# A change to a kernel

A Trainium2 kernel in Tile. Each change is traced through the code before it is run; then its result is given, and at the end why.

## The inputs

From the reference program:

~~~python
D_MODEL = 1024
BATCH = 1
SEQ = 2048
DEPTH = 1
DEC_BATCH = 8
DEC_SEQ = 4
PAST_LEN = 8192
PAGE_SIZE = 128
HG_HEADS = 4
HG_DK = 128
HG_DV = 128
HG_FWIDTH = HG_HEADS * HG_DK
HG_WIDTH = HG_HEADS * HG_DV
HG_CHUNK = 64
N_Q = 8
N_KV = 2
HEAD_DIM = 64
GROUP = N_Q // N_KV
WINDOW = 128
ROT_DIM = HEAD_DIM // 4
ROPE_THETA = 500000.0
SWA_WIDTH = N_Q * HEAD_DIM
D_FF = 4 * D_MODEL
EPS = 1e-6
NEG_INF = -1e30
IN_SPLITS = (HG_FWIDTH, HG_FWIDTH, HG_WIDTH, HG_WIDTH, SWA_WIDTH, N_KV * HEAD_DIM, N_KV * HEAD_DIM, D_MODEL, D_MODEL)
D_IN = sum(IN_SPLITS)
kernel_name = "hgrn2_swa_sink_gated_hybrid_step"
_drawn_inputs = setup_inputs
def setup_inputs(seed: int = 0) -> dict:
    key = jax.random.key(seed)
    ks = jax.random.split(key, 18)
    f32 = jnp.float32
    wb = min(WINDOW, PAST_LEN)
    nrm = lambda k, s, sc: jax.random.normal(k, s, f32) * sc
    return {
        "x_prompt": nrm(ks[0], (BATCH, SEQ, D_MODEL), 1.0),
        "x_sample": nrm(ks[1], (DEC_BATCH, DEC_SEQ, D_MODEL), 1.0),
        "cache_swa_k": nrm(ks[2], (DEPTH, DEC_BATCH, wb, N_KV, HEAD_DIM), 1.0),
        "cache_swa_v": nrm(ks[3], (DEPTH, DEC_BATCH, wb, N_KV, HEAD_DIM), 1.0),
        "state_hgrn": nrm(ks[4], (DEPTH, DEC_BATCH, HG_HEADS, HG_DK, HG_DV), 0.3),
        "w_in": nrm(ks[5], (DEPTH, D_MODEL, D_IN), D_MODEL ** -0.5),
        "hgrn_lb_logits": nrm(ks[6], (DEPTH + 1, HG_FWIDTH), 0.5),
        "hgrn_norm_w": 1.0 + nrm(ks[7], (DEPTH, HG_HEADS, HG_DV), 0.02),
        "sinks": nrm(ks[8], (DEPTH, N_Q), 1.0),
        "w_up_a": nrm(ks[9], (DEPTH, HG_WIDTH, D_MODEL), HG_WIDTH ** -0.5),
        "w_up_b": nrm(ks[10], (DEPTH, SWA_WIDTH, D_MODEL), SWA_WIDTH ** -0.5),
        "w_o": nrm(ks[11], (DEPTH, D_MODEL, D_MODEL), D_MODEL ** -0.5),
        "norm1_w": 1.0 + nrm(ks[12], (DEPTH, D_MODEL), 0.02),
        "norm2_w": 1.0 + nrm(ks[13], (DEPTH, D_MODEL), 0.02),
        "w_ff1": nrm(ks[14], (DEPTH, D_MODEL, D_FF), D_MODEL ** -0.5),
        "w_ff2": nrm(ks[15], (DEPTH, D_FF, D_MODEL), D_FF ** -0.5),
        "normf_w": 1.0 + nrm(ks[16], (D_MODEL,), 0.02),
    }
def setup_inputs(seed=0):
    import zlib
    import numpy as np
    out = dict(_drawn_inputs(seed))
    spreads = {}
    factors = {'hgrn_norm_w': 21.727,
     'sinks': 200.0,
     'norm2_w': 8.612,
     'normf_w': 23.457,
     'w_up_b': 5.098}
    for name, (base, spread) in spreads.items():
        noise = np.random.default_rng([zlib.crc32(name.encode()), seed]).standard_normal(out[name].shape)
        drawn = base * np.exp(spread * noise) if base else spread * noise
        out[name] = __import__('jax').numpy.asarray(drawn.astype(out[name].dtype))
    for name, factor in factors.items():
        out[name] = (out[name] * factor).astype(out[name].dtype)
    return out
~~~

## The kernel

This version passes the check below. Parts that the changes do not touch are left out, as marked.

~~~python
from contextlib import ExitStack
import concourse.bass as bass
import concourse.tile as tile
from concourse import mybir
from concourse._compat import with_exitstack
F32 = mybir.dt.float32
F32R = mybir.dt.float32r
BF16 = mybir.dt.bfloat16
U8 = mybir.dt.uint8
AF = mybir.ActivationFunctionType
ALU = mybir.AluOpType
AX = mybir.AxisListType
PSUM = bass.MemoryType.PSUM
P = 128
D = 1024
KD = D // P
HH = 4
# ... lines 18 to 28 left out
NS = DB * DS
BT = 512
GC = 256
C_HQ, C_HF, C_HI, C_HG, C_SQ, C_GA, C_GB = 0, 512, 1024, 1536, 2048, 2816, 3840
# ... lines 33 to 42 left out
):
# ... lines 44 to 51 left out
    nsb = nblk // 2
    OPW = 8 * TM
    cp = ctx.enter_context(tc.tile_pool(name="cp", bufs=1))
    big = ctx.enter_context(tc.tile_pool(name="big", bufs=1))
    cm_ctx = ExitStack()
    wp = ctx.enter_context(tc.tile_pool(name="wp", bufs=1))
    pp = ctx.enter_context(tc.tile_pool(name="pp", bufs=1, space=PSUM))
    cm = cm_ctx.enter_context(tc.tile_pool(name="cm", bufs=1, reuse_waits="tile"))
    def op(slot, dt, name):
        return big.tile([P, OPW], dt, tag=f"o{slot}", name=name)
    def wtile(dt, name):
        return wp.tile([P, 1024], dt, tag="w", bufs=12, name=name)
    def psum(tag, bufs, name):
        return pp.tile([P, 512], F32, tag=tag, bufs=bufs, name=name)
    def mm_ps(name):
        return psum("mm", 2, name)
    def tp_ps(name):
        return psum("tp", 2, name)
    def hg_ps(name):
# ... lines 71 to 78 left out
    def small(name, n, bufs=4):
# ... lines 80 to 82 left out
    n1c, n2c, l0, l1, nfc = cols[:, 0:8], cols[:, 8:16], cols[:, 16:20], cols[:, 20:24], cols[:, 28:36]
# ... lines 84 to 104 left out
    st = cm.tile([P, HH, P], F32, name="state")
# ... lines 106 to 110 left out
        for (p0, p1, src) in parts:
# ... lines 112 to 118 left out
    def split_in(hi, lo):
        nc.scalar.copy(hi, F(lo))
        nc.vector.tensor_tensor(lo, F(lo), F(hi), ALU.subtract)
    def unit_rows(w, k0, a, c0, nc_, name):
        src = w[k0 * P:(k0 + a) * P, c0:c0 + nc_].rearrange("(k p) c -> p k c", p=P)
        return unit([(0, P, src)], a, name)
    def gemm_T(ps, n, wts, acts, t0):
        nk = len(wts)
        for k in range(nk):
            wh, wl = wts[k]
# ... lines 129 to 134 left out
    def gemm_N(ps, n, wts, acts, r0, nr):
        nk = len(wts)
        for k in range(nk):
            wh, wl = wts[k]
# ... lines 139 to 144 left out
    def gemm_NK(w, c0, outs, acts, name, hook=None):
        for i in range(KD // 2):
            uh, ul = unit_rows(w, 2 * i, 2, c0, 512, f"{name}{i}")
            for (ps, r0, nr) in outs:
# ... lines 149 to 154 left out
                    nc.tensor.matmul(ps[0:nr], ll, uh[:, kk, :], start=False, stop=(k == KD - 1))
            if hook is not None:
                hook(i)
    def rstd_of(dst, ssq, n):
        nc.gpsimd.tensor_scalar(dst, ssq, 1.0 / n, EPS, ALU.mult, ALU.add)
        w = dst.shape[1]
        nc.gpsimd.tensor_tensor(dst, dst, negh[0:dst.shape[0]].broadcast_to([dst.shape[0], w]), ALU.pow)
    def sum_sq(dst, src, n, junk=None):
        if junk is None:
# ... lines 164 to 183 stand in the diff
            nc.scalar.copy(dst[:, t0:t0 + ln], rb)
    def rstd_row(dst, sq, n, tmp, name):
        rs = tmp("ns", f"rs_{name}")[0:WT[n], 0:n // WT[n]]
        stat(rs, sq, n, name)
        spread(dst, rs, n, name)
    class Norm:
        def __init__(u, tmp, n, w, name):
            u.tmp, u.n, u.w, u.N, u.acc = tmp, n, w, name, None
        def add(u, x, eng=nc.gpsimd):
            if u.acc is None:
                u.acc = u.tmp("na", f"na_{u.N}")[:, 0:u.n]
                nc.scalar.activation(u.acc, x, AF.Square)
            else:
                q = u.tmp("nq", f"nq_{u.N}")[:, 0:u.n]
                nc.scalar.activation(q, x, AF.Square)
                eng.tensor_tensor(u.acc, u.acc, q, ALU.add)
        def end(u):
            rstd_row(u.acc, u.acc, u.n, u.tmp, u.N)
        def scale(u, k, x):
            nc.vector.scalar_tensor_tensor(x, x, u.w[:, k:k + 1], u.acc, ALU.mult, ALU.mult)
    def split_out(dh, dl, src):
        nc.scalar.copy(dh, src)
        nc.vector.tensor_tensor(dl, src, F(dh), ALU.subtract)
    def prod(ps, wv, av, k0, t0, n, first, last=True):
        for k in range(4):
# ... lines 209 to 212 left out
            nc.tensor.matmul(ps, wl, ah, start=False, stop=(last and k == 3), skip_group_check=not first)
    tt = nc.vector.tensor_tensor
    class Wpair:
        def __init__(u, N, n, src, wt):
            u.N, u.n, u.src, u.wt, u.ops = f"{N}_{n}", n, src, wt, {}
        def done(u, name, raw):
            v = (u.wt if name in ("T3", "T4") else wtile)(F32R, f"w1{name}_{u.N}").rearrange("p (s k c) -> p s k c", s=2, k=4)
            split_out(v[:, 0], v[:, 1], raw)
            u.ops[name] = v
        def early(u):
            v = wtile(F32, f"w1r0_{u.N}").rearrange("p (s k c) -> p s k c", s=2, k=4)
            for kh in range(2):
                nc.sync.dma_start(v[:, kh], u.src(u.n, kh)[:, 0:P].rearrange("(k p) c -> p k c", p=P))
                u.done(f"B{kh + 1}1", v[:, kh])
        def rest(u):
            b = []
            for kh in range(2):
                v = wtile(F32, f"w1r{kh + 1}_{u.N}").rearrange("p (k c) -> p k c", k=4)
# ... lines 231 to 247 left out
    class Unit:
        def __init__(u, idx, w, t0, ln, A, st, fin):
            u.n, u.w, u.t0, u.ln, u.N = w.n, w.ops, t0, ln, f"{w.N}_{t0}"
            u.free = False
            u.ring, u.pair, u.A, u.st_, u.fin = (mm_ps, tp_ps)[idx // 2 % 2], w, A, st, fin
        def st(u, name):
            return u.st_(u.ln, f"{name}_{u.N}")
        def mm(u, ps, wn, an, first):
            prod(ps, u.w[wn], u.A[an], 0, u.t0, u.ln, first, True)
        def snap(u, name):
            x = u.st(name)
            if u.p1 is None:
                nc.scalar.copy(x, u.pB)
            else:
                tt(x, u.pB, u.p1, ALU.add)
            return x
        def a(u, chain=True):
            pB = (u.ring if chain else sw_ps)("fB_" + u.N)[:, 0:u.ln]
# ... lines 266 to 270 left out
            u.c11 = s1 if chain else u.st("c11")
            pC = hg_ps("fC_" + u.N)[:, 0:u.ln]
            u.mm(pC, "B21", "A12", True)
            tt(u.c11, pC, s1, ALU.add)
            u.fin(u, "c11", u.c11)
        def b(u):
            first = u.pB is None
            if first:
                u.pB = u.ring("fB2_" + u.N)[:, 0:u.ln]
            u.mm(u.pB, "T2", "S2", first)
            u.c12 = u.snap("c12")
            u.pD = sw_ps("fD_" + u.N)[:, 0:u.ln]
            u.mm(u.pD, "T1", "S1", True)
            if u.free:
                u.pB, u.p1, u.c21 = u.ring("fB3_" + u.N)[:, 0:u.ln], u.c12, u.st("c21")
            u.mm(u.pB, "T3", "S3", u.free)
            u.c22 = u.snap("c22")
            if u.free:
                tt(u.c21, u.pB, u.c12, ALU.add)
            tt(u.c22, u.pD, u.c22, ALU.add)
            u.fin(u, "c22", u.c22)
        def c(u):
            if u.free:
                u.pB = u.ring("fB4_" + u.N)[:, 0:u.ln]
            u.mm(u.pB, "T4", "A22", u.free)
            if u.free:
                tt(u.c21, u.pB, u.c21, ALU.add)
            else:
                u.c21 = u.st("c21") if u.p1 is None else u.snap("c21")
            u.fin(u, "c21", u.c21, u.pB if u.p1 is None else None)
# ... lines 301 to 307 stand in the diff
        if free:
            units[-1].free, units[-1].ring = True, mm_ps
        for i in range(ahead):
            if i % nch == 0:
                units[i].pair.early()
            units[i].a(i < 4)
            early(i)
        for i, u in enumerate(units):
            if i % nch == 0:
                u.pair.rest()
            if i >= ahead:
                u.a(not u.free)
            if i:
                units[i - 1].c()
# ... lines 322 to 327 stand in the diff
    def geometry(bi):
        smp = bi == nblk - 1
        ns = NS if smp else 0
        T = bt + ns
        if T > 256:
            h0 = ns + bt // 2
            halves = [(0, h0), (h0, T - h0)]
        else:
            halves = [(0, T)]
        segs = halves if T > 512 else [(0, T)]
        tiles = ([("s", 0, NS, -1)] if smp else []) + [("p", ns + c * P, P, c) for c in range(ncb)]
        return smp, ns, T, segs, halves, tiles
    def start_T(bi):
        T = geometry(bi)[2]
        return [op(g, F32R, f"hT{g}_b{bi}")[:, 0:8 * T].rearrange("p (s k t) -> p s k t", s=2, k=4) for g in range(2)]
    Ths = [bt + geometry(2 * b + 1)[1] // 2 for b in range(nsb)]
    off = [2 * bt * b for b in range(nsb)]
    hraw = [tc.dram_tile([KD * P, 2 * Ths[b]], F32, name=f"hraw{b}") for b in range(nsb)]
    x1d = [tc.dram_tile([KD * P, 2 * Ths[b]], F32, name=f"x1d{b}") for b in range(nsb)]
    h2d = [tc.dram_tile([KD * P, 2 * Ths[b]], F32, name=f"h2d{b}") for b in range(nsb)]
    sd = [{n: tc.dram_tile([4 * P, Ths[b]], F32, name=f"d{n}_{b}") for n in ("S1", "S2", "S3", "S4")} for b in range(nsb)]
    NZ = HH + 2 * KD
    zd = [tc.dram_tile([NZ * P, 2 * Ths[b]], F32, name=f"z{b}") for b in range(nsb)]
    zqk = [tc.dram_tile([bt, 768], F32, name=f"zqk{b}") for b in range(nsb)]
    def opT(b, slot, name):
        return op(slot, F32R, f"{name}_{b}")[:, 0:8 * Ths[b]].rearrange("p (s k t) -> p s k t", s=2, k=4)
    def lo_(v):
        return F(v)[:, 1]
    def kmaj(x, r0, nk, c0, n):
        return x[r0 * P:(r0 + nk) * P, c0:c0 + n].rearrange("(k p) t -> p k t", p=P)
    hT_next = [opT(0, g, "hT") for g in range(2)]
    wk_ctx = ExitStack()
    wk = wk_ctx.enter_context(tc.tile_pool(name="wk0", bufs=1, reuse_waits="tile"))
    na_bufs = 2
    def wk_tmp(tag, name):
        if tag == "ns":
            return small(name, 8)
        return wk.tile([P, TM], F32, tag=tag, bufs=(na_bufs if tag == "na" else 1), name=name) if tag == "na" or na_bufs == 3 else t2(name)
    def norm_x(x, k, rb):
        nc.vector.scalar_tensor_tensor(x, x, n1c[:, k:k + 1], rb, ALU.mult, ALU.mult)
    def raw8(slot, n, name):
        return op(slot, F32, name)[:, 0:KD * n].rearrange("p (k t) -> p k t", k=KD)
    def split_k(v, k, x):
        split_out(v[k // 4][:, 0, k % 4], v[k // 4][:, 1, k % 4], x)
    x0, sq0 = raw8(6, bt, "x0"), raw8(5, bt, "sq0")
# ... lines 373 to 395 left out
    nc.vector.tensor_scalar(hn5, cols[:, 24:28], 0.5, None, ALU.mult)
    snk = cm.tile([P, NQ], F32, name="snk")
    nc.gpsimd.dma_start(snk, sinks[0].partition_broadcast(P))
    NP = DFF // P // 2
    wT = {o: tc.dram_tile([NP * P, 512], F32, name=f"w2_{o}") for o in ("T1", "T2", "T3", "T4")}
    def w2_sums(i):
        r0, r1 = t4(f"ws{i}0"), t4(f"ws{i}1")
        for kh, r in enumerate((r0, r1)):
# ... lines 404 to 406 left out
        tt(t3, b22, b12, ALU.subtract)
        tt(b12, b12, b11, ALU.subtract)
        tt(b22, b22, b12, ALU.subtract)
        tt(b21, b21, b22, ALU.subtract)
# ... lines 411 to 413 left out
    def sum_next():
        if sums:
            w2_sums(sums.pop(0))
    class Stat:
        def __init__(u, c0, n, name):
            u.c0, u.n, u.N = c0, n, name
            u.rs = cm.tile([P, 8], F32, name=f"rs_{name}")[0:WT[n], 0:n // WT[n]]
            u.todo = [lambda: u.load(0)] + [lambda k=k: [u.add(), u.load(k)] for k in range(1, KD)] + [lambda: [u.add(), stat(u.rs, u.acc, u.n, u.N)]]
        def load(u, k):
            u.x = wk.tile([P, TM], F32, tag="nx", bufs=2, name=f"nx_{u.N}{k}")[:, 0:u.n]
            nc.sync.dma_start(u.x, xT[k * P:(k + 1) * P, u.c0:u.c0 + u.n])
            if k == 0:
                u.acc = None
        def add(u):
            nc.scalar.activation(u.x if u.acc is not None else u.first(), u.x, AF.Square)
            if u.acc is None:
                u.acc = u.a
            else:
                tt(u.acc, u.acc, u.x, ALU.add)
        def first(u):
            u.a = wk_tmp("na", f"na_{u.N}")[:, 0:u.n]
            return u.a
    stats = {"h1": Stat(bt, bt, "h1")}
    for o in range(2):
        stats[f"z{o}"] = Stat(off[1] + o * Ths[1], Ths[1], f"z{o}")
    side = {0: [[f] for f in stats["h1"].todo], 1: [[f, g] for f, g in zip(stats["z0"].todo, [None] + stats["z1"].todo)] + [[None, stats["z1"].todo[-1]]]}
    def side_next(b):
        if side.get(b):
# ... lines 442 to 447 stand in the diff
        Th = Ths[b]
        for x, (r0, c0) in zip(r, ((0, 0), (4, 0), (0, Th), (4, Th))):
            nc.sync.dma_start(x, h2d[b][(r0 + k) * P:(r0 + k + 1) * P, c0:c0 + Th])
        a11, a12, a21, a22, s1, s2 = r
        if v is not None:
            split_k(v, k, a11)
            split_k(v, 4 + k, a12)
        tt(s1, a21, a22, ALU.add)
        tt(s2, s1, a11, ALU.subtract)
        tt(a21, a11, a21, ALU.subtract)
        tt(a12, a12, s2, ALU.subtract)
        for n, x in (("S2", s2), ("S1", s1), ("S3", a21), ("S4", a12)):
            nc.gpsimd.dma_start(sd[b][n][k * P:(k + 1) * P, :], x)
    def op_load(b, v, x, r0, c0, now=True):
        out = []
        for k in range(0, 4, 2):
            nc.gpsimd.dma_start(lo_(v)[:, k:k + 2], kmaj(x, r0 + k, 2, c0, Ths[b]))
            out.append(lambda k=k: split_in(v[:, 0, k:k + 2], v[:, 1, k:k + 2]))
            if now:
                out.pop()()
        return out
    def ff_src(b, nm):
        return {"A11": (h2d[b], 0, 0), "A12": (h2d[b], 4, 0), "A22": (h2d[b], 4, Ths[b])}.get(nm) or (sd[b][nm], 0, 0)
    zS4 = tc.dram_tile([4 * P, Ths[-1]], F32, name="zS4")
    ff_ops = {}
    for bi in range(nblk):
        smp, ns, T, segs, halves, tiles = geometry(bi)
        B = f"b{bi}"
        def pieces(s0_, n):
# ... lines 477 to 481 left out
            else:
                out.append(("p", 0, n, s0_ - ns))
            return out
        odd = bi % 2 == 1
        sb = bi // 2
        hT_cur = hT_next
        chunks = chunks_of(Ths[sb])
# ... lines 489 to 525 left out
        def colN(c0, name, fn, hook=None):
            us = [unit_rows(w_in, 4 * i, 4, c0, 256, f"{name}{i}") for i in range(2)]
            wts = [(us[k // 4][0][:, k % 4, :], us[k // 4][1][:, k % 4, :]) for k in range(KD)]
# ... lines 529 to 534 left out
        def colN512(c0, name, fn, hook=None):
            rings = [mm_ps, mm_ps, hg_ps, hg_ps, sw_ps]
# ... lines 537 to 618 left out
        if zs and not odd:
            stage = [wk.tile([P, 768], F32, tag="stg", bufs=4, name=f"stg{c}") for c in range(ncb)]
            def st_skv(ps, kind, c, nr):
                nc.scalar.copy(stage[c][:, 512:768], ps)
            def st_sq(ps, kind, c, nr):
                nc.scalar.activation(qk_out(stage[c][:, 0:512]), qk_in(ps), AF.Copy, scale=HD ** -0.5)
                nc.scalar.dma_start(zqk[sb][c * P:(c + 1) * P, :], stage[c])
            colN(C_SQ + 512, f"skv{B}", st_skv)
            while late:
                late.pop(0)()
            colN512(C_SQ, f"sq{B}", st_sq)
            Th = Ths[sb]
            r0, r1 = z_half
            A = {"A11": hT_cur[0], "A12": hT_cur[1], "S1": opT(sb, 2, "zS1"), "S2": opT(sb, 3, "zS2"), "S3": opT(sb, 6, "zS3")}
            for k in range(4):
                a11, a12, a21, a22 = r0[:, k], r0[:, 4 + k], r1[:, k], r1[:, 4 + k]
                s1, s2 = (wk.tile([P, Th], F32, tag="zs", bufs=4, name=f"z{g}{k}") for g in ("s1", "s2"))
                tt(s1, a21, a22, ALU.add)
                tt(s2, s1, a11, ALU.subtract)
                tt(a21, a11, a21, ALU.subtract)
                tt(a12, a12, s2, ALU.subtract)
                nc.gpsimd.dma_start(zS4[k * P:(k + 1) * P, :], a12)
                for n, x in (("S2", s2), ("S1", s1), ("S3", a21)):
                    split_out(A[n][:, 0, k], A[n][:, 1, k], x)
            A["A22"] = opT(sb, 5, "zA22")
            op_load(sb, A["A22"], hraw[sb], 4, Th)
            A["S4"] = opT(sb, 4, "zS4")
            op_load(sb, A["S4"], zS4, 0, 0)
            wk_ctx.close()
            with tc.tile_pool(name=f"zp{sb}", bufs=1, reuse_waits="tile") as zp:
                def z_fin(u, blk, x, ps=None):
                    o, nh = int(blk[1]) - 1, int(blk[2]) - 1
                    zi = 2 * u.n + nh
                    if zi >= HH:
                        nc.scalar.activation(x, x if ps is None else ps, AF.Tanh, scale=0.5)
                    elif ps is not None:
                        nc.scalar.copy(x, ps)
                    q = nc.scalar if zi >= HH else nc.gpsimd
                    c0 = o * Th + u.t0
                    q.dma_start(zd[sb][zi * P:(zi + 1) * P, c0:c0 + u.ln], x)
                def z_src(n, kh):
                    zi = 2 * n
                    c0 = C_HQ + zi * P if zi < HH else (C_GB + (zi - HH) * P if zi < HH + KD else C_GA + (zi - HH - KD) * P)
                    return w_in[kh * 4 * P:(kh + 1) * 4 * P, c0:c0 + 2 * P]
# ... lines 663 to 669 stand in the diff
            na_bufs = 1
        z0 = bt if odd else 0
        (qW, kW, fW, aW), (qS, kS, fS, aS), aflat, SV, qT, vN, qkv = lay()
        if smp:
            vS = wk.tile([NS, 512], F32, tag="vS", name="vS")
        if smp and zs:
            nc.gpsimd.dma_start(qS, zd[sb][0:HH * P, z0:z0 + NS].rearrange("(h p) t -> p h t", p=P))
        def ev_sq(ps, kind, c, nr):
            ti = c if kind == "p" else ncb
            nc.scalar.activation(qk_out(qkv[0:nr, ti, 0:512]), qk_in(ps), AF.Copy, scale=HD ** -0.5)
        def ev_skv(ps, kind, c, nr):
            ti = c if kind == "p" else ncb
            nc.scalar.copy(qkv[0:nr, ti, 512:768], ps)
        if not zs:
            colN512(C_HI, f"hi{B}", ev_v)
            while late:
                late.pop(0)()
            for h in range(HH):
                colT(C_HQ, h, f"hq{B}{h}", ev_q)
        if odd or not zs:
            colN512(C_SQ, f"sq{B}", ev_sq)
            while late:
                late.pop(0)()
# ... lines 693 to 697 left out
        def rotary_T(ti, nr, rr, r0, name):
            v = qkv[0:nr, ti, 0:640].rearrange("p (h d) -> p h d", d=HD)
            x16, xa, xb = v[:, :, 0:16], v[:, :, 0:8], v[:, :, 8:16]
            cc = rr[0:nr, 0:16].unsqueeze(1).broadcast_to([nr, 10, 16])
            sa = rr[0:nr, 16:24].unsqueeze(1).broadcast_to([nr, 10, 8])
            sb = rr[0:nr, 24:32].unsqueeze(1).broadcast_to([nr, 10, 8])
            r1 = small("r1_" + name, 160, 1)[0:nr].rearrange("p (h d) -> p h d", d=16)
            nc.gpsimd.tensor_tensor(r1[:, :, 0:8], xb, sa, ALU.mult)
            nc.gpsimd.tensor_tensor(r1[:, :, 8:16], xa, sb, ALU.mult)
            nc.gpsimd.tensor_tensor(x16, x16, cc, ALU.mult)
            nc.gpsimd.tensor_tensor(x16, x16, r1, ALU.add)
            tp = tp_ps("qT_" + name)
            for g in range(G):
                nc.tensor.transpose(tp[:, g * P:g * P + nr], qkv[0:nr, ti, g * P:(g + 1) * P], ident[0:nr, 0:nr])
            nc.scalar.copy(qT[:, :, r0:r0 + nr], tp.rearrange("p (g t) -> p g t", g=G)[:, :, 0:nr])
            tk = tp_ps("kT_" + name)
            nc.tensor.transpose(tk[:, 0:nr], qkv[0:nr, ti, 512:640], ident[0:nr, 0:nr])
            kt = wk.tile([P, P], F32, tag="kt", bufs=4, name="kt_" + name)
# ... lines 716 to 788 left out
        def swa_scores(c):
            cg = bi * ncb + c
            r0 = ns + c * P
            N = f"{B}c{c}"
# ... lines 793 to 831 left out
        def swa_values(c):
            cg = bi * ncb + c
            r0 = ns + c * P
            N = f"{B}c{c}"
# ... lines 836 to 886 left out
        def hgrn_out(ops, nr, name):
# ... lines 888 to 890 left out
            rs = small("ors_" + name, 4)
# ... lines 892 to 911 left out
        for c in range(ncb):
            cg = bi * ncb + c
            N = f"{B}o{c}"
# ... lines 915 to 971 left out
        def gate(c0, j, uu, acts, dst, z):
            js = slice((j % 2) * P, (j % 2 + 1) * P)
# ... lines 974 to 1017 left out
        if odd:
            wk_ctx.close()
            wk_ctx = ExitStack()
            wk = wk_ctx.enter_context(tc.tile_pool(name=f"wo{sb}", bufs=1, reuse_waits="tile"))
# ... lines 1022 to 1024 left out
        c0 = z0
# ... lines 1026 to 1028 left out
        todo = []
        if last_b:
            def get(nm, slot):
                ff_ops[nm] = opT(0, slot, nm)
                op_load(0, ff_ops[nm], *ff_src(0, nm))
            ff_ops = {}
# ... lines 1035 to 1053 left out
        else:
            Tn = Ths[sb + 1]
            hT_next = [opT(sb + 1, g, "hT") for g in range(2)]
            z_half = [raw8(4 + g, Tn, f"zh{g}") for g in range(2)]
            half = []
            for o, xr in enumerate(z_half):
                rbz = wk_tmp("na", f"rb_z{o}")[:, 0:Tn]
                def loads(o=o, xr=xr):
                    for k in range(0, KD, 2):
                        nc.sync.dma_start(xr[:, k:k + 2], kmaj(xT, k, 2, off[sb + 1] + o * Tn, Tn))
# ... lines 1064 to 1070 left out
                half.append((loads, lambda o=o, rbz=rbz: spread(rbz, stats[f"z{o}"].rs, Tn, f"z{o}"), fin1))
            (ld0, rb0_, fin0), (ld1, rb1_, fin1_) = half
            todo += [ld0, rb0_, lambda: [ld1(), fin0(0)], lambda: [rb1_(), fin0(4)], lambda: fin1_(0), lambda: fin1_(4)]
        n2 = Norm(wk_tmp, T, n2c, f"f{B}")
        rings = (sw_ps, mm_ps, hg_ps)
        for n in range(0, KD, 2):
            uo = [unit_rows(w_o, 4 * kh, 4, n * P, 2 * P, f"wo{B}{n}{kh}") for kh in range(2)]
            ps = [[rings[j % 3](f"wo{B}{j}_{t0}")[:, 0:ln] for (t0, ln) in segs] for j in (n, n + 1)]
# ... lines 1079 to 1086 left out
            for j in range(2):
                for i, (t0, ln) in enumerate(segs):
                    xo = x1[:, n + j, t0:t0 + ln]
                    nc.vector.scalar_tensor_tensor(xo, ps[j][i], 0.5, xo, ALU.mult, ALU.add)
                n2.add(x1[:, n + j], nc.vector if last_b else nc.gpsimd)
                nc.gpsimd.dma_start(x1d[sb][(n + j) * P:(n + j + 1) * P, z0:z0 + T], x1[:, n + j])
                if todo:
                    todo.pop(0)()
        while todo:
            todo.pop(0)()
        def h2_out(n2=n2, x1=x1, sb=sb, z0=z0, T=T):
            n2.end()
            for k in range(KD):
                n2.scale(k, x1[:, k])
                nc.gpsimd.dma_start(h2d[sb][k * P:(k + 1) * P, z0:z0 + T], x1[:, k])
        late.append(h2_out)
# ... lines 1103 to 1108 stand in the diff
        Th = Ths[sb]
        chunks = chunks_of(Th)
        def opv(slot, name):
            return op(slot, F32R, f"{name}_{sb}")[:, 0:8 * Th].rearrange("p (s k t) -> p s k t", s=2, k=4)
        NP = DFF // P // 2
        KG = NP // 4
# ... lines 1115 to 1128 stand in the diff
                if blk == "c21":
                    nc.scalar.activation(x, x if ps is None else ps, AF.Relu)
                    nc.scalar.activation(x, x, AF.Square)
                else:
                    relu2(x)
                if blk != "c12":
                    return
                s1, s2, s3, s4 = u.st("s1"), u.st("s2"), u.c21, u.st("s4")
                tt(s1, u.c21, u.c22, ALU.add)
                tt(s3, u.c11, u.c21, ALU.subtract)
                tt(s2, s1, u.c11, ALU.subtract)
                tt(s4, u.c12, s2, ALU.subtract)
                for o, y_ in (("A11", u.c11), ("A12", u.c12), ("A22", u.c22), ("S1", s1), ("S2", s2), ("S3", s3), ("S4", s4)):
                    nc.gpsimd.dma_start(us[o][u.n // 4][u.n % 4 * P:(u.n % 4 + 1) * P, u.t0:u.t0 + u.ln], y_)
# ... lines 1143 to 1162 stand in the diff
                    return x.rearrange("p (k c) -> p k c", k=nk)
                def load(o, x):
                    if o[0] == "T":
                        src = wT[o][r0:r0 + nk * P, cs].rearrange("(k p) c -> p k c", p=P)
                    else:
                        kh, nh = int(o[1]) - 1, int(o[2]) - 1
                        src = w2.rearrange("(k h p) c -> h p k c", h=2, p=P)[kh, :, k0:k0 + nk, nh * 512 + c0:nh * 512 + c0 + nc_]
                    nc.sync.dma_start(v3(x), src)
                N = f"w2{o}_{name}"
                if o[0] == "T":
                    wh, wl = wtile(F32R, "h" + N), wtile(F32R, "l" + N)
                    load(o, F(wl))
                    split_in(wh, wl)
                    return v3(wh), v3(wl)
                x = wtile(F32, "r" + N)
                load(o, x)
                wh, wl = split_w(x, N)
                return v3(wh), v3(wl)
            def u_load(o, g):
                av = opv(next(slots), f"f2{o}{g}")
                for k in range(0, 4, 2):
# ... lines 1184 to 1219 stand in the diff
                nc.tensor.matmul(ps, wh, al, start=False, stop=False, skip_group_check=cont)
# ... lines 1221 to 1248 stand in the diff
                    for j in range(4):
                        js = slice(j * P, (j + 1) * P)
                        for k in range(4):
                            for ci, (t0, ln) in enumerate(chunks):
                                gemm2(banks[j][ci], wb[k // 2][0][:, k % 2, js], wb[k // 2][1][:, k % 2, js], av, t0, ln, k,
                                      fresh[si] and g == 0 and k == 0, g == KG - 1 and k == 3, not fresh[si])
# ... lines 1255 to 1296 stand in the diff
def _constants(seq, past=8192):
    import math
    import numpy as np
    i = np.arange(P)
    cf = np.zeros((P, 268), np.float32)
    cf[:, 0:128] = i[:, None] <= i[None, :]
    cf[:, 128:256] = i[:, None] > i[None, :]
    cf[0:NS, 256:264] = np.arange(NS)[:, None] // DS == np.arange(DB)[None, :]
    cf[:, 264:268] = i[:, None] // DS % G == np.arange(G)[None, :]
    cu = np.zeros((P, 368), np.float32)
    r = np.arange(16)
    for li, m in enumerate(LEVELS[:5]):
# ... lines 1309 to 1330 left out
def _results(yT, shape):
    import numpy as np
    n = yT.shape[1] - NS - BT
    y = yT.T
# ... lines 1335 to 1357 left out
~~~

## The check

Each version is built for the chip and then run in the instruction-level simulator with its race detector on. The run must end, and the outputs must be finite and agree with the reference within bounds. A version can fail by a data race, a semaphore race, a deadlock, NaN or inf, wrong values, a read of memory that it has not written, or a refusal by the build. The simulator fills memory that was never written with NaN and refuses most reads of bytes that still belong to an earlier tile. Tile gives a tile its slot at its first write; tiles of one tag take their slots in the order in which the code first writes them, while other ready work may be reordered; a deadlock over slots is found when the kernel is built.

## Change 1, to the kernel above

~~~diff
--- before.py
+++ after.py
@@ -164,20 +164,20 @@
             junk = wk.tile([P, 1024], BF16, tag="junk", bufs=1, name="junk")
         nc.scalar.activation(junk[0:src.shape[0], 0:n], src, AF.Square, accum_out=dst)
     WT = {256: 128, 512: 128, 264: 88, 528: 88, 544: 68}
-    def stat(rs, sq, n, name):
+    def stat(rs, sq, n, name, ring=tp_ps):
         w = WT[n]
         nt = n // w
         for t0, ln in chunks_of(n):
-            ps = tp_ps(f"n_{name}_{t0}")[0:w].rearrange("p (c e) -> p c e", e=P)[:, 0:ln // w]
+            ps = ring(f"n_{name}_{t0}")[0:w].rearrange("p (c e) -> p c e", e=P)[:, 0:ln // w]
             for i in range(ln // w):
                 nc.tensor.transpose(ps[:, i], sq[:, t0 + i * w:t0 + (i + 1) * w], ident)
             nc.vector.tensor_reduce(rs[:, t0 // w:(t0 + ln) // w], ps, AX.X, ALU.add)
         nc.vector.tensor_scalar(rs, rs, 1.0 / D, EPS, ALU.mult, ALU.add)
         nc.gpsimd.tensor_tensor(rs, rs, negh[0:w].broadcast_to([w, nt]), ALU.pow)
-    def spread(dst, rs, n, name):
+    def spread(dst, rs, n, name, ring=tp_ps):
         w = WT[n]
         for t0, ln in chunks_of(n):
-            rb = tp_ps(f"rb_{name}_{t0}")[:, 0:ln]
+            rb = ring(f"rb_{name}_{t0}")[:, 0:ln]
             for i in range(ln // w):
                 c = t0 // w + i
                 nc.tensor.transpose(rb[:, i * w:(i + 1) * w], rs[:, c:c + 1].broadcast_to([w, P]), ident[0:w, 0:w])
@@ -301,7 +301,7 @@
             u.mm(u.pD, "B22", "S4", False)
             tt(u.c12, u.pD, u.c12, ALU.add)
             u.fin(u, "c12", u.c12)
-    def strassen_T(N, npairs, src, chunks, A, st, fin, ahead, early, free, wt):
+    def strassen_T(N, npairs, src, chunks, A, st, fin, ahead, early, mid, free, wt):
         ws = [Wpair(N, n, src, wt) for n in range(npairs)]
         nch = len(chunks)
         units = [Unit(i, ws[i // nch], *chunks[i % nch], A, st, fin) for i in range(npairs * nch)]
@@ -322,6 +322,8 @@
             if i % nch == 0:
                 u.pair.late()
             u.b()
+            if i == 0:
+                mid()
         units[-1].c()
     def chunks_of(n):
         return [(0, n)] if n <= 512 else [(0, n // 2), (n // 2, n // 2)]
@@ -442,6 +444,8 @@
             for f in side[b].pop(0):
                 if f:
                     f()
+    def none():
+        pass
     late = []
     steps = (("A12", "B21"), ("S1", "T1"), ("S4", "B22"), ("S3", "T3"), ("A11", "B11"), ("S2", "T2"), ("A22", "T4"))
     def ff_sums(b, v, r, k):
@@ -663,7 +667,7 @@
                 def z_st(ln, name):
                     return zp.tile([P, ln], F32, tag="st", bufs=(16 if len(chunks) == 1 else 15), name=name)
                 strassen_T(f"z{sb}", NZ // 2, z_src, chunks, A,
-                           z_st, z_fin, 6 if len(chunks) == 1 else 10, lambda i: None, False,
+                           z_st, z_fin, 6 if len(chunks) == 1 else 10, lambda i: None, none, False,
                            lambda dt, name: zp.tile([P, 1024], dt, tag="we", bufs=(1 if len(chunks) == 1 else 4), name=name))
             wk_ctx = ExitStack()
             wk = wk_ctx.enter_context(tc.tile_pool(name=f"wk{sb}", bufs=1, reuse_waits="tile"))
@@ -1103,6 +1107,29 @@
     h2_out()
     wk_ctx.close()
     cm_ctx.close()
+    class Fin:
+        def __init__(f, c0, ln, y, x, ns, q, ring=tp_ps):
+            f.ring, f.c0, f.ln, f.y, f.x, f.ns, f.q, f.acc, f.N = ring, c0, ln, y, x, ns, q, None, f"y{c0}"
+        def sq(f, *js):
+            for j in js:
+                x = f.x("acc" if f.acc is None else "sq")
+                nc.scalar.activation(x, f.y(j), AF.Square)
+                if f.acc is None:
+                    f.acc = x
+                else:
+                    tt(f.acc, f.acc, x, ALU.add)
+        def stat(f):
+            f.rs = f.ns(f"rs_{f.N}")[0:WT[f.ln], 0:f.ln // WT[f.ln]]
+            stat(f.rs, f.acc, f.ln, f.N, f.ring)
+        def spread(f):
+            f.rb = f.x("rb")
+            spread(f.rb, f.rs, f.ln, f.N, f.ring)
+        def out(f, *js):
+            for j in js:
+                y = f.y(j)
+                nc.vector.scalar_tensor_tensor(y, y, nfc[:, j:j + 1], f.rb, ALU.mult, ALU.mult)
+                f.q.dma_start(yT[j * P:(j + 1) * P, f.c0:f.c0 + f.ln], y)
+    f1 = None
     for sb in range(nsb):
         smp, ns, T, segs, halves, tiles = geometry(2 * sb + 1)
         ns2 = ns // 2
@@ -1115,14 +1142,24 @@
         OPS = ("A11", "A12", "A22", "S1", "S2", "S3", "S4")
         us = {o: [tc.dram_tile([4 * P, Th], F32, name=f"u_{o}_{g}_{sb}") for g in range(KG)] for o in OPS}
         with tc.tile_pool(name=f"f1_{sb}", bufs=1, reuse_waits="tile") as fp:
-            hooks = []
-            for nm, slot in (("S3", 2), ("A22", 3), ("S4", 6)) if sb == 0 else (("S2", 4), ("S1", 5), ("S3", 2), ("A22", 3), ("S4", 6)):
-                ff_ops[nm] = v = opv(slot, nm)
-                hooks += op_load(sb, v, *ff_src(sb, nm), now=False)
+            def get(nm, slot):
+                ff_ops[nm] = opv(slot, nm)
+                return op_load(sb, ff_ops[nm], *ff_src(sb, nm), now=False)
+            if sb == 0:
+                hooks = get("S3", 2) + get("A22", 3) + get("S4", 6)
+                hooks = [[], [], []] + [hooks[i:i + 2] for i in range(0, 6, 2)]
+            else:
+                f1.x = lambda r: fp.tile([P, f1.ln], F32, tag="fa" if r == "acc" else "fs", name=f"fx_{r}")
+                f1.ns = lambda name: fp.tile([P, 8], F32, tag="ns", name=name)
+                hooks = [[lambda: f1.sq(0, 1, 2, 3)], [lambda: f1.sq(4, 5, 6, 7)], late_ops[0:2], [f1.stat], late_ops[2:4], [f1.spread], [lambda: f1.out(0, 1, 2)],
+                         [lambda: f1.out(3, 4, 5)], [lambda: f1.out(6, 7)], [lambda: s4_load.extend(get("S4", 6))]]
+            s4_load = []
             def early(i):
-                for _ in range(2 if i >= (3 if sb == 0 else 4) else 0):
-                    if hooks:
-                        hooks.pop(0)()
+                for f in hooks[i]:
+                    f()
+            def mid():
+                for f in s4_load:
+                    f()
             def relu2(x):
                 nc.vector.scalar_tensor_tensor(x, x, 0.0, x, ALU.max, ALU.mult)
             def f1_fin(u, blk, x, ps=None):
@@ -1143,20 +1180,34 @@
             strassen_T(f"f{sb}", NP, lambda n, kh: w1[kh * 4 * P:(kh + 1) * 4 * P, 2 * n * P:2 * (n + 1) * P],
                        chunks, ff_ops,
                        lambda ln, name: fp.tile([P, ln], F32, tag="st", bufs=12 * len(chunks), name=name),
-                       f1_fin, 6 if len(chunks) == 1 else 10, early, True, lambda dt, name: fp.tile([P, 1024], dt, tag="we", bufs=2, name=name))
+                       f1_fin, 6 if len(chunks) == 1 else 10, early, mid, True, lambda dt, name: fp.tile([P, 1024], dt, tag="we", bufs=2, name=name))
         last = sb == nsb - 1
         fresh = (True, True, False, True, True, False, True)
         close = fresh[1:] + (True,)
         if len(chunks) == 1:
+            late_ops = []
             ra, rb = (tp_ps, tp_ps, hg_ps, hg_ps), (mm_ps, mm_ps, sw_ps, sw_ps)
             rings = (ra, rb, rb, ra, rb, rb, (hg_ps, hg_ps, mm_ps, mm_ps))
         else:
             rings = ((tp_ps, hg_ps, mm_ps, sw_ps),) * 6 + ((hg_ps, mm_ps, sw_ps, hg_ps),)
+        last = sb == nsb - 1
         slots = iter([0, 1] + [2, 3, 4, 5] * 8)
         with tc.tile_pool(name=f"f2_{sb}", bufs=1, reuse_waits="tile") as fp:
-            yacc = [[fp.tile([P, Th], F32, tag=f"y{o}{j}", name=f"y{o}{j}_{sb}") for j in range(KD)] for o in range(2)]
-            def y_tmp(tag, name):
+            if last:
+                y1, xo = None, raw8(6, Th, f"xo{sb}")
+            else:
+                y1, xo = raw8(6, Th, f"y1_{sb}"), fp.tile([P, 6, Ths[sb + 1]], F32, name=f"xo{sb}")
+            yacc = [[y1[:, j] if o and not last else fp.tile([P, Th], F32, tag=f"y{o}{j}", name=f"y{o}{j}_{sb}") for j in range(KD)] for o in range(2)]
+            def f2_ns(name):
                 return fp.tile([P, 8], F32, tag="ns", bufs=2, name=name)
+            def fin_of(o, t0, ln, regs, q):
+                regs, n = dict(regs), [0]
+                def x(r):
+                    if r == "sq":
+                        n[0] += 1
+                        r = f"sq{n[0] % 2}"
+                    return xo[:, regs[r], t0:t0 + ln]
+                return Fin(off[sb] + o * Th + t0, ln, lambda j: yacc[o][j][:, t0:t0 + ln], x, f2_ns, q)
             def w2_blk(o, k0, nk, c0, nc_, name):
                 r0, cs = k0 * P, slice(c0, c0 + nc_)
                 def v3(x):
@@ -1184,36 +1235,6 @@
                     nc.sync.dma_start(lo_(av)[:, k:k + 2], us[o][g][k * P:(k + 2) * P, :].rearrange("(k p) t -> p k t", p=P))
                     split_in(av[:, 0, k:k + 2], av[:, 1, k:k + 2])
                 return av
-            class Fin:
-                def __init__(f, o, t0, ln, regs):
-                    f.o, f.t0, f.ln, f.regs, f.acc, f.N = o, t0, ln, regs, None, f"y{sb}{o}{t0}"
-                def y(f, j):
-                    return yacc[f.o][j][:, f.t0:f.t0 + f.ln]
-                def x(f, r):
-                    return xo[:, r, f.t0:f.t0 + f.ln]
-                def load(f, j):
-                    c0 = f.o * Th + f.t0
-                    nc.sync.dma_start(f.x(f.regs[j]), x1d[sb][j * P:(j + 1) * P, c0:c0 + f.ln])
-                def add(f, j, eng=nc.gpsimd):
-                    x = f.x(f.regs[j])
-                    tt(f.y(j), f.y(j), x, ALU.add)
-                    nc.scalar.activation(x, f.y(j), AF.Square)
-                    if f.acc is None:
-                        f.acc = x
-                    else:
-                        eng.tensor_tensor(f.acc, f.acc, x, ALU.add)
-                def end(f):
-                    f.rb = f.x(f.regs["rb"])
-                    rstd_row(f.rb, f.acc, f.ln, y_tmp, f.N)
-                def out(f, j, fast=False):
-                    y = f.y(j)
-                    if fast:
-                        nc.vector.scalar_tensor_tensor(y, y, nfc[:, j:j + 1], f.rb, ALU.mult, ALU.mult)
-                    else:
-                        nc.scalar.activation(y, y, AF.Copy, scale=nfc[:, j:j + 1])
-                        nc.gpsimd.tensor_tensor(y, y, f.rb, ALU.mult)
-                    c0 = off[sb] + f.o * Th + f.t0
-                    (nc.sync if last else nc.gpsimd).dma_start(yT[j * P:(j + 1) * P, c0:c0 + f.ln], y)
             def gemm2(ps, wh, wl, av, t0, ln, k, first, lastk, cont=False):
                 ah, al = av[:, 0, k, t0:t0 + ln], av[:, 1, k, t0:t0 + ln]
                 nc.tensor.matmul(ps, wh, ah, start=first, stop=False, skip_group_check=cont)
@@ -1221,28 +1242,28 @@
                 nc.tensor.matmul(ps, wl, ah, start=False, stop=lastk, skip_group_check=cont)
             def evac(si, j, t0, ln, ps):
                 c11, c12, c21, c22 = (yacc[o][4 * h + j][:, t0:t0 + ln] for o in range(2) for h in range(2))
-                sets, adds = (((c11,), ()), ((c22,), ()), ((c12,), ()), ((c21,), (c22,)), ((), (c11,)), ((), (c12, c22, c21)), ((), (c21,)))[si]
-                for o in sets:
-                    nc.scalar.copy(o, ps)
-                for o in adds:
+                for o in ((c11,), (c22,), (c12,), (c21, c22), (c11,), (c12, c22, c21), (c21,))[si]:
                     tt(o, ps, o, ALU.add)
-            f0 = Fin(0, 0, Th, {**{j: j for j in range(KD)}, "rb": 1})
-            cut = Th // 2 if last else Th
-            f1 = [Fin(1, t0, ln, {4: 2, 5: 3, 6: 4, 7: 5, 0: 6, 1: 7, 2: 3, 3: 4, "rb": 5})
-                  for t0, ln in (((0, cut), (cut, Th - cut)) if last else ((0, Th),))]
+            f0 = fin_of(0, 0, Th, {"acc": 0, "sq0": 1, "sq1": 2, "rb": 3}, nc.gpsimd)
+            cut = Th // 2
+            f1s = [fin_of(1, t0, cut, {"acc": 4, "sq0": 5, "sq1": 6, "rb": 7}, nc.sync) for t0 in (0, cut)]
+            if not last:
+                f1 = Fin(off[sb] + Th, Th, lambda j, y1=y1: y1[:, j], None, None, nc.gpsimd, hg_ps)
+            n_si = 6 if last else 7
             todo = []
-            for si, (ao, wo) in enumerate(steps[:6]):
+            for si, (ao, wo) in enumerate(steps[:n_si]):
                 if fresh[si]:
                     banks = [[rings[si][j](f"f2_{sb}_{si}_{j}_{t0}")[:, 0:ln] for (t0, ln) in chunks] for j in range(4)]
                 if si == 1 and not last:
                     nv = [opT(sb + 1, g, f"A1{g}") for g in range(2)]
-                    rr = raw8(6, Ths[sb + 1], f"fr{sb + 1}")
-                    todo = [lambda k=k: ff_sums(sb + 1, nv, [rr[:, i] for i in range(6)], k) for k in range(4)]
+                    todo = [lambda k=k: ff_sums(sb + 1, nv, [xo[:, i] for i in range(6)], k) for k in range(4)]
+                    todo = [f for t in todo for f in (none, none, none, t, none, none, none, none)]
                     ff_ops = {"A11": nv[0], "A12": nv[1]}
                 if si == 5:
-                    xo = raw8(6, Th, f"xo{sb}")
-                    todo += [lambda: [f0.load(j) for j in range(4)], lambda: [f0.load(j) for j in range(4, 8)],
-                             lambda: [f0.add(0), f0.add(1)], lambda: [f0.add(2), f0.add(3)]]
+                    todo += [none] * 8 + [lambda: f0.sq(0), lambda: f0.sq(1), lambda: f0.sq(2), lambda: f0.sq(3)]
+                elif si == 6:
+                    todo = [lambda: f0.sq(4, 5), lambda: f0.sq(6, 7), none, f0.stat, none, none, f0.spread] + [lambda j=j: f0.out(j) for j in range(KD)]
+                    late_ops = []
                 for g in range(KG):
                     av = u_load(ao, g)
                     wb = [w2_blk(wo, 4 * g + 2 * h, 2, 0, 512, f"{sb}{g}{h}") for h in range(2)]
@@ -1255,42 +1276,51 @@
                         if g == KG - 1:
                             for ci, (t0, ln) in enumerate(chunks):
                                 evac(si, j, t0, ln, banks[j][ci])
-                    if todo and (si == 5 or g % 2):
-                        todo.pop(0)()
+                        if todo:
+                            todo.pop(0)()
+                    if g == 0 and si < 4:
+                        o, h = ((0, 0), (1, 1), (0, 1), (1, 0))[si]
+                        for j in range(4 * h, 4 * h + 4):
+                            nc.gpsimd.dma_start(yacc[o][j], x1d[sb][j * P:(j + 1) * P, o * Th:(o + 1) * Th])
+                    if si == 6:
+                        for f in late_ops[0:2] if g >= 2 else []:
+                            f()
+                        late_ops = late_ops[2:] if g >= 2 else late_ops
+                        nm = ("S2", "S1", "S3", "A22")[g]
+                        ff_ops[nm] = opT(sb + 1, (4, 5, 2, 3)[g], nm)
+                        late_ops += op_load(sb + 1, ff_ops[nm], *ff_src(sb + 1, nm), now=False)
             while todo:
                 todo.pop(0)()
+            if not last:
+                continue
             ao, wo = steps[6]
             avs = [u_load(ao, g) for g in range(KG)]
-            def none():
-                pass
-            def each(fn, *js):
-                return lambda: [getattr(f, fn)(j) for f in f1 for j in js]
-            todo = [lambda j=j: f0.add(j) for j in range(4, KD)]
-            todo = todo[2:] + [each("load", 0, 1)] + todo[:2] + [each("load", 4, 5, 6, 7), none, none, none, f0.end]
-            outs = [lambda j=j: f0.out(j) for j in range(KD)]
-            todo += [each("add", 4), outs[0], each("add", 5), outs[1], each("add", 6), each("load", 2, 3), each("add", 7)] + outs[2:]
+            todo = [lambda: f0.sq(4), lambda: f0.sq(5), lambda: f0.sq(6), lambda: f0.sq(7), none, none, f0.stat, none, none, none, f0.spread]
+            todo += [lambda j=j: f0.out(j) for j in range(KD)] + [lambda j=j: [f.sq(j) for f in f1s] for j in range(4, KD)]
+            end0 = [none, none, none, f1s[0].stat, none, f1s[0].spread, lambda: f1s[0].out(0, 1, 2, 3), lambda: f1s[0].out(4, 5, 6, 7)]
             for jp in range(2):
                 wts = []
                 for g in range(KG):
                     wts.append(w2_blk(wo, 4 * g, 4, jp * 256, 256, f"{sb}{g}_{jp}"))
-                for f in f1:
+                for fi, f in enumerate(f1s):
+                    t0 = fi * cut
                     for j in range(2):
                         js = slice(j * P, (j + 1) * P)
-                        ps = rings[6][2 * jp + j](f"f2_{sb}_6_{jp}{j}_{f.t0}")[:, 0:f.ln]
+                        ps = rings[6][2 * jp + j](f"f2_{sb}_6_{jp}{j}_{t0}")[:, 0:cut]
                         for g in range(KG):
                             for k in range(4):
-                                gemm2(ps, wts[g][0][:, k, js], wts[g][1][:, k, js], avs[g], f.t0, f.ln, k, g == 0 and k == 0, g == KG - 1 and k == 3)
-                            for _ in range(1 if last else 2):
-                                if todo:
-                                    todo.pop(0)()
-                        evac(6, 2 * jp + j, f.t0, f.ln, ps)
-                        f.add(2 * jp + j, nc.vector)
-                    if jp == 1:
-                        while todo:
-                            todo.pop(0)()
-                        f.end()
-                        for j in range(KD):
-                            f.out(j, last and j < 6)
+                                gemm2(ps, wts[g][0][:, k, js], wts[g][1][:, k, js], avs[g], t0, cut, k, g == 0 and k == 0, g == KG - 1 and k == 3)
+                            if todo:
+                                todo.pop(0)()
+                        evac(6, 2 * jp + j, t0, cut, ps)
+                        f.sq(2 * jp + j)
+                    if jp == 1 and fi == 0:
+                        todo += end0
+            while todo:
+                todo.pop(0)()
+            f1s[1].stat()
+            f1s[1].spread()
+            f1s[1].out(*range(KD))
 _INS = ["cache_swa_k", "cache_swa_v", "state_hgrn", "w_in", "sinks", "w_up_a", "w_up_b", "w_o", "w_ff1", "w_ff2"]
 _OUTS = ["y_prompt", "y_sample", "new_k_prompt", "new_v_prompt", "new_s_prompt", "new_k_sample", "new_v_sample", "new_s_sample"]
 _DEV = ["yT"] + _OUTS[2:]
~~~

### Trace

1. Hunks in order.
 - `stat`/`spread` gain `ring=tp_ps`, the PSUM tag used.
 - `strassen_T` gains `mid`, called after `units[0].b()`. `none()` is added, and the z call passes it.
 - `Fin` moves outside the `sb` loop. `f1 = None` is added.
 - The f1 phase has new `hooks`, `get`, `s4_load`, and tags `fa`, `fs`, `ns`.
 - In the f2 phase, `y1` sits in slot o6 and `xo` is a pool tile when not last. x1d is loaded straight into `yacc`, and `evac` only adds.
 - When not last, si=6 joins the main loop and preloads S2, S1, S3, A22. The second half's normalisation moves into the next f1 phase.
 - The last block's tail has a new `todo` schedule.

2. Sizes. `Ths` is 512 and 528 (bt 512, NS 32). `chunks_of` gives one chunk of 512, then two of 264. DFF is 4096, so NP=16 and KG=4. `ahead` is 6, then 10. Every width passed to `WT` (512, 528, 264) is a key.

3. Arguments. `strassen_T(..., ahead, early, mid, free, wt)` is called with `lambda i: None, none, False, lambda...` and with `early, mid, True, lambda...`. Both match. `none` is defined before the block loop. Inside `Fin.stat`, the bare call `stat(...)` skips class scope and finds the outer function, and `spread` does likewise.

4. Hooks at sb=0. `get` returns two splits each, six in all. The list is three empties plus three pairs, length 6, and i runs 0..5. The splits fall at i=3, 4, 5. `s4_load` is empty.

5. Hooks at sb=1 need ten entries: sq, sq, late 0:2, stat, late 2:4, spread, out, out, out, S4. That is ten. Is `late_ops` four long when sliced? At si=6 it starts empty. g=0 adds S2's two; g=1 adds S1's two. g=2 runs S2's, keeps S1's, adds S3's. g=3 runs S1's, keeps S3's, adds A22's. Four remain, S3 then A22, and both pairs run at hooks 2 and 4. The sb=1 branch does not reset the list before that.

6. Is S4 read before its hi half exists? `get("S4", 6)` at i=9 queues the lo DMAs, and the splits run in `mid` after `units[0].b()`. The printed `b` uses S2, S1, S3. The line `u.mm(u.pD, "B22", "S4", False)` follows the end of `fin(u, "c21", ...)`, so it belongs to `c`. `units[0].c()` is reached at i=1 through `if i: units[i - 1].c()`, after `mid`. `get` mutates the dict already passed as `A`, so the lookup finds S4. Lines 266–270 of `a` are left out; the visible part uses A12, which is present along with A11. The order holds.

7. Slots in f2. The iterator gives 0, 1, then 2,3,4,5 repeated. By si=6, 24 have been drawn, so position (24−2) mod 4 = 2 and the next are 4, 5, 2, 3. The preload uses `(4, 5, 2, 3)[g]` after the matmuls of that g. Each preload therefore follows the only reader of its slot, and no later `u_load` in this block wants it. Slots 0 and 1 are drawn only at si=0, and A11/A12 are first written from si=1 on. No cycle of slots forms.

8. Are the preloaded DRAM sums written? At si=1 `todo` has four groups of eight, 32 entries. Each si pops 16 (4 g by 4 j). The sums run at pops 4, 12, 20, 28, inside si=1 and si=2, and write `sd[1]`; the reads are at si=6. A22 comes from `h2d[1]`, complete since `h2_out()`. The rows `xo[:, 0..5]` are 528 wide, which fits `[P, 6, 528]`.

9. Residual loads. After g=0 of si 0..3 the pairs (0,0), (1,1), (0,1), (1,0) load c11, c22, c12, c21. The first adds at g=3 are si0 c11, si1 c22, si2 c12, si3 c21 and c22. Every add follows its load in program order, and Tile tracks that dependency. The later adds (c11; c12, c22, c21; c21) equal the old ones. Old sets followed by a residual add give the same sum. No NaN is read.

10. `y1` in slot 6. Its first write is the load at si=1 g=0, after f1_0's last S4 use. Its last reads are the output DMAs of hooks 6–8, and S4 takes the slot at hook 9. `lambda j, y1=y1` binds the tile, so the later `y1 = None` is harmless. `f1` is not rebound when last.

11. `f0`. At si=5 the list is 8 nones plus sq(0..3); c11 became final at si=4. When not last, si=6 has 15 entries against 16 pops: sq 4–7 (c12 final at si=5), stat, spread, eight outs. Registers 0–3 of `xo` are free by then. `f1s` at sb=0 names registers 4–7, but it is never used there, so index 7 of a 6-row tile is not formed.

12. PSUM. At si=6 of sb=0 the banks are hg, hg, mm, mm. `f0` uses tp, last held by si=3 and evacuated. In f1_1 the units 0–3 keep mm and tp open (`u.a(i < 4)`, ring by `idx // 2 % 2`), so a tp request there would wait on a `b` issued later. `f1` was built with `hg_ps`, whose other user is the short-lived `fC`. That possible deadlock is avoided. In the last tail the rings are hg, mm, sw, hg, and stat uses tp, which is free after si=5.

13. Last tail. `todo` has 11+8+4 = 23 entries. jp=0 pops 16; jp=1 fi=0 pops the remaining 7. Each `f1s` then holds squares 0,1 (jp=0), 4–7, and 2,3 after evacuation. `end0` has 8 entries and fi=1 offers 8 pops, so `f1s[0]` finishes with all eight squares in. `f1s[1]` finishes after the loop. The first call sets `acc` from j=0, and order does not matter to the sum. Registers 4–7 are sliced at t0, disjoint from `f0`'s 0–3.

14. Space. f2_0 is 16384+12672+64, below the former 32768+64. f1_1 is 24·1056 + 8192 + 2·2048 + 32 = 37664. The z pool of sb=1 is 15·1056 + 4·4096 = 32224, coexisting with `cm`, whose tiles take about 7000 bytes. `cm` and `wk` are closed by f1_1, and `big`, `wp`, `cp` are common. So f1_1 peaks below a total that already fits.

15. Engines. The final scale is a Vector `scalar_tensor_tensor` on SBUF operands with a [P,1] scalar. GpSimd touches only SBUF and DMA; the Trainium skill's PSUM page bars it from PSUM, and `stat`'s `pow` works on `rs` in SBUF. Output columns `off[sb] + o*Th + t0` tile yT without overlap: 0, 512, 1024, 1552, 1816.

16. No fault was found. The riskiest access is the deferred S4 with its split in `mid`, closed by S4 being read only in `c`, which first runs at i=1. Next is the carried `f1` over slot 6, closed by S4's load coming after the last `f1.out`. The forecast is a pass, with left-out lines the remaining doubt.

Verdict before the run: it passes the check (chance of passing: 86 in 100).

### Result

The version passed the check.

## Why change 1 passed

A near version deadlocked:

~~~text
DeadlockException: Deadlock detected!
Tile S4_1_19967 (needed by I-19968, InstDMACopy from kernel.py::468) is waiting for a slot of tag 'o6' of pool 'big' (bufs=1); all of that tag's slots are held by y1_0_17459.
Tile n_y512_0_19719 (needed by I-19720, InstMatmult from kernel.py::173) is waiting for a slot of tag 'tp' of pool 'pp' (bufs=2); all of that tag's slots are held by fB_f1_1_0_19654, fB_f1_1_264_19688.
Tile w1T3_f1_1_20143 (needed by I-20144, InstTensorCopy from kernel.py::205) is waiting for a slot of tag 'we' of pool 'f1_1' (bufs=2); all of that tag's slots are held by w1T3_f1_0_19987, w1T4_f1_0_19990.
[cut]
~~~

From that version to this one:

~~~diff
--- before.py
+++ after.py
@@ -165,9 +165,9 @@
         nc.scalar.activation(junk[0:src.shape[0], 0:n], src, AF.Square, accum_out=dst)
     WT = {256: 128, 512: 128, 264: 88, 528: 88, 544: 68}
-    def stat(rs, sq, n, name):
+    def stat(rs, sq, n, name, ring=tp_ps):
         w = WT[n]
         nt = n // w
         for t0, ln in chunks_of(n):
-            ps = tp_ps(f"n_{name}_{t0}")[0:w].rearrange("p (c e) -> p c e", e=P)[:, 0:ln // w]
+            ps = ring(f"n_{name}_{t0}")[0:w].rearrange("p (c e) -> p c e", e=P)[:, 0:ln // w]
             for i in range(ln // w):
                 nc.tensor.transpose(ps[:, i], sq[:, t0 + i * w:t0 + (i + 1) * w], ident)
@@ -175,8 +175,8 @@
         nc.vector.tensor_scalar(rs, rs, 1.0 / D, EPS, ALU.mult, ALU.add)
         nc.gpsimd.tensor_tensor(rs, rs, negh[0:w].broadcast_to([w, nt]), ALU.pow)
-    def spread(dst, rs, n, name):
+    def spread(dst, rs, n, name, ring=tp_ps):
         w = WT[n]
         for t0, ln in chunks_of(n):
-            rb = tp_ps(f"rb_{name}_{t0}")[:, 0:ln]
+            rb = ring(f"rb_{name}_{t0}")[:, 0:ln]
             for i in range(ln // w):
                 c = t0 // w + i
@@ -1109,6 +1109,6 @@
     cm_ctx.close()
     class Fin:
-        def __init__(f, c0, ln, y, x, ns, q):
-            f.c0, f.ln, f.y, f.x, f.ns, f.q, f.acc, f.N = c0, ln, y, x, ns, q, None, f"y{c0}"
+        def __init__(f, c0, ln, y, x, ns, q, ring=tp_ps):
+            f.ring, f.c0, f.ln, f.y, f.x, f.ns, f.q, f.acc, f.N = ring, c0, ln, y, x, ns, q, None, f"y{c0}"
         def sq(f, *js):
             for j in js:
@@ -1121,8 +1121,8 @@
         def stat(f):
             f.rs = f.ns(f"rs_{f.N}")[0:WT[f.ln], 0:f.ln // WT[f.ln]]
-            stat(f.rs, f.acc, f.ln, f.N)
+            stat(f.rs, f.acc, f.ln, f.N, f.ring)
         def spread(f):
             f.rb = f.x("rb")
-            spread(f.rb, f.rs, f.ln, f.N)
+            spread(f.rb, f.rs, f.ln, f.N, f.ring)
         def out(f, *js):
             for j in js:
@@ -1249,5 +1249,5 @@
             f1s = [fin_of(1, t0, cut, {"acc": 4, "sq0": 5, "sq1": 6, "rb": 7}, nc.sync) for t0 in (0, cut)]
             if not last:
-                f1 = Fin(off[sb] + Th, Th, lambda j, y1=y1: y1[:, j], None, None, nc.gpsimd)
+                f1 = Fin(off[sb] + Th, Th, lambda j, y1=y1: y1[:, j], None, None, nc.gpsimd, hg_ps)
             n_si = 6 if last else 7
             todo = []
~~~

The place most easily broken is the carried normalisation `f1`, whose `stat` and `spread` run as hooks 3 and 5 of the last feed-forward pass. There `units[i].a(i < 4)` keeps `fB` accumulators open, and `(mm_ps, tp_ps)[idx // 2 % 2]` gives units 2 and 3 both `tp` slots. Their release needs `b` and `c`, written after the ten-trip `ahead` loop.

The near version drew `n_y512_0` from `tp`; its message names the holders as `fB_f1_1_0` and `fB_f1_1_264`, units 2 and 3. The other two lines complete the cycle. Unit 2 needs `w1T3_f1_1`, which waits for `we` slots held by `w1T3_f1_0` and `w1T4_f1_0`. The first pair's `c` calls need `S4`. `S4` waits for slot `o6`, held by `y1_0` until `f1.out`, which needs the statistics. The link from the `we` slots to `S4` is likely, read from `c`, since the message does not print it.

Passing `hg_ps` to `Fin` breaks the cycle. Its other user in those trips is `fC`, evacuated at once by `tt(u.c11, pC, s1, ALU.add)`. The deciding rule, that a tile waits until its tag has a free slot, comes from the message and the stated slot rule.

On a chip. No chip run of this version is shown, and a pass in the simulator leaves that open.

The trace in hindsight. The forecast was right. Step 12 decided it: it named units 0–3 as keeping `mm` and `tp` open, a `tp` request there as waiting on a later `b`, and `hg_ps` as the escape, which is the near version's deadlock. Step 10 supplied the `y1` and `S4` link over slot 6.

No step's conclusion is false, but some details are, among them: step 2's list of widths leaves out 544, which `Norm` passes for the last block and which is a key of `WT`, and step 9 counts the `si=3` add of c22 as a first add, though its first is at `si=1`. The result settles the deferred `S4` split of step 6 and the space comparison of step 14. The `bufs` of `hg_ps` and part of `a` are left out, so steps 6 and 12 rested partly on unseen lines.

To carry over. When work that needs a PSUM tile is moved into a loop that opens accumulators ahead of their consumers, list which tags those accumulators hold at that trip, and take the tile from a tag whose users are evacuated within the same trip.
